# A change to a kernel

A Trainium2 kernel in raw Bass for eight cores. Each change is traced through the code before it is run; then its result is given, and at the end why.

## The inputs

From the reference program:

~~~python
D_MODEL = 1024
BATCH = 8
SEQ = 2048
DEPTH = 2
DEC_BATCH = 128
DEC_SEQ = 1
PAST_LEN = 16384
PAGE_SIZE = 128
N_MIXERS = 2
N_LAYERS_A = (DEPTH + 1) // 2
N_LAYERS_B = DEPTH // 2
D_FF = 2816
CONV_A_WIDTH = 31
CONV_B_WIDTH = 3
RMS_EPS = 1e-6
LN_EPS = 1e-5
FFN_RES_WEIGHT = 0.5
kernel_name = "hybrid_conformer_shortconv_decoder_step"
def setup_inputs(seed: int = 0) -> dict:
    key = jax.random.key(seed)
    ks = iter(jax.random.split(key, 32))
    f32 = jnp.float32
    D = D_MODEL
    def nrm(shape, scale):
        return jax.random.normal(next(ks), shape, f32) * scale
    def gain(shape):
        return 1.0 + 0.02 * jax.random.normal(next(ks), shape, f32)
    return {
        "x_prompt": nrm((BATCH, SEQ, D), 1.0),
        "x_sample": nrm((DEC_BATCH, DEC_SEQ, D), 1.0),
        "state_conv_a": nrm((N_LAYERS_A, DEC_BATCH, CONV_A_WIDTH - 1, D), 1.0),
        "state_conv_b": nrm((N_LAYERS_B, DEC_BATCH, CONV_B_WIDTH - 1, D), 1.0),
        "ffn1_norm": gain((DEPTH, D)),
        "ffn1_w_gate": nrm((DEPTH, D, D_FF), D ** -0.5),
        "ffn1_w_up": nrm((DEPTH, D, D_FF), D ** -0.5),
        "ffn1_w_down": nrm((DEPTH, D_FF, D), D_FF ** -0.5),
        "mix_norm": gain((DEPTH, D)),
        "ffn2_norm": gain((DEPTH, D)),
        "ffn2_w_gate": nrm((DEPTH, D, D_FF), D ** -0.5),
        "ffn2_w_up": nrm((DEPTH, D, D_FF), D ** -0.5),
        "ffn2_w_down": nrm((DEPTH, D_FF, D), D_FF ** -0.5),
        "final_norm": gain((D,)),
        "a_w_pw1": nrm((N_LAYERS_A, D, 2 * D), D ** -0.5),
        "a_b_pw1": nrm((N_LAYERS_A, 2 * D), 0.02),
        "a_w_dw": nrm((N_LAYERS_A, CONV_A_WIDTH, D), CONV_A_WIDTH ** -0.5),
        "a_b_dw": nrm((N_LAYERS_A, D), 0.02),
        "a_ln_g": gain((N_LAYERS_A, D)),
        "a_ln_b": nrm((N_LAYERS_A, D), 0.02),
        "a_w_pw2": nrm((N_LAYERS_A, D, D), D ** -0.5),
        "a_b_pw2": nrm((N_LAYERS_A, D), 0.02),
        "b_w_in": nrm((N_LAYERS_B, D, 3 * D), D ** -0.5),
        "b_w_conv": nrm((N_LAYERS_B, CONV_B_WIDTH, D), CONV_B_WIDTH ** -0.5),
        "b_w_out": nrm((N_LAYERS_B, D, D), D ** -0.5),
    }
~~~

## The kernel

This version passes the check below. Parts that the changes do not touch are left out, as marked.

~~~python
import collections
import contextlib
import numpy as np
import concourse.bass as bass
import concourse.mybir as mybir
from concourse.bass_utils import run_bass_kernel_spmd
F32 = mybir.dt.float32
BF16 = mybir.dt.bfloat16
U8 = mybir.dt.uint8
I16 = mybir.dt.int16
U32 = mybir.dt.uint32
AF = mybir.ActivationFunctionType
ALU = mybir.AluOpType
AX = mybir.AxisListType
NCORES = 8
D = 1024
DFF = 2816
SEQ = 2048
NSAMP = 16
TT = SEQ + NSAMP
KC = 8
CA_W = 31
CB_W = 3
TILES = [(0, 412), (412, 412), (824, 412), (1236, 412), (1648, 416)]
NT = len(TILES)
LASTP = SEQ - TILES[-1][0]
PW2_NEEDS = [(0,), (1,), (2,), (3,), (3, 4)]
CONV_TILES = [(0, 512), (512, 512), (1024, 512), (1536, 512), (2048, 16)]
FFN_GROUPS = [(0, 6), (6, 8), (14, 8)]
RMS_EPS = 1e-6
LN_EPS = 1e-5
C_FFN1N = (0, 8)
C_MIXN = (16, 24)
C_FFN2N = (32, 40)
C_FINN = 48
C_BPW1 = 56
C_BDW = 72
C_LNG = 80
C_LNB = 88
C_BPW2 = 96
C_WDW = 104
C_WCB = 352
C_ID32 = 376
C_EPS_RMS = 408
C_EPS_LN = 409
NCONST = 416
PH = 4
PW = SEQ // PH
JTAPS = [9, 9, 8, 8]
JOFF = [0, 9, 18, 26]
NTAP = 34
VPAD = 8
VW = VPAD + PW
NG = D // 32
DG_SLOTS = 3
NSLOT = 6
SLOT_ELEMS = 2048
HB_W = 2080
O_X = 0
O_XN = O_X + KC * TT * 4
O_HB = O_XN + KC * TT * 2
O_WR = O_HB + KC * HB_W * 2
O_CONST = O_WR + NSLOT * SLOT_ELEMS * 2
O_WQP = O_CONST + NCONST * 4
O_MASK = O_WQP + NG * NTAP * 4
O_ONES = O_MASK + 64
O_ST = O_ONES + 256
O_RS = O_ST + 4096
O_SQ = O_RS + 4096
O_S = O_SQ + 8192
O_CB = O_S
O_DG = O_CB + 16384
O_SM = O_DG + DG_SLOTS * 4 * 9 * 32 * 2
O_VLAST = O_SM
O_VS = O_VLAST + 1024
O_SA = O_VS + 512
O_SO = O_SA + 3840
O_TS = O_SO + 1920
O_CSB = O_TS + 128
O_QS = O_CSB + 512
O_U = O_S
O_T = O_U + 16384
O_SB = O_T + 8192
NPAIR = 2
HALVES = NPAIR
TW = TILES[0][1]
HW = TILES[NT - 1][1] // 2
O_TSUM = O_S
O_TSUM2 = O_TSUM + NPAIR * 4 * 4 * TW * 2
O_WSUM = O_TSUM2 + 3 * 4 * HW * 2
O_WSUM3 = O_WSUM + 4 * 1024
O_ACCB = max(O_SB + 4096, O_QS + 512, O_WSUM3 + 4 * 1024)
ARENA = O_ACCB + 1024
DMA_SCRATCH = 8192
NPLACE = 4
X_PIECES = [4, 2, 2, 1, 1]
SUM_AT = 3
NORMAL_ORDER = [(jj, ti) for jj in range(2) for ti in range(NT)]
FIRST_ORDER = [(0, 0), (0, 1), (1, 0), (1, 1), (0, 2), (1, 2), (0, 3), (1, 3), (0, 4), (1, 4)]
FFN_NORM = [0, 2, 3, 5]
FFN_FIRST_UPDATE = [0, 4, 7, 11]
PW2_UPDATE = 3
BOUT_UPDATE = 10
NORM_AFTER_UPDATE = {2: 1, 3: 2, 6: 3, 9: 4, 10: 5, 13: 6}
NORM_GAIN = [C_FFN1N[0], C_MIXN[0], C_FFN2N[0], C_FFN1N[1], C_MIXN[1], C_FFN2N[1], C_FINN]
FINAL = 6
CONV_ITEMS = [(q, c) for q in range(PH) for c in range(KC)]
NITEM = len(CONV_ITEMS)
class Signal:
    def __init__(self, by, name, step=1):
        self.by = by
        self.name = name
        self.step = step
        self.value = {}
        self.place = {}
    def bind(self, handle, clock):
        self.handle = handle
        self.total = 0
        self.clock = clock
    def up(self, *key):
        self.total += self.step
        self.clock[self.by] = self.clock.get(self.by, 0) + self.step
        assert self.value.setdefault(key, self.total) == self.total, (self.name, key)
        self.place[key] = self.clock[self.by]
        return self.handle, self.step
    def at(self, *key):
        return self, self.value.get(key, self.step), self.place.get(key, self.step)
class Waits:
    def __init__(self):
        self.covered = {}
    def new(self, *marks):
        out = []
        for mark in marks:
            if mark is None:
                continue
            sig, value, place = mark
            if self.covered.get(sig.by, 0) < place:
                self.covered[sig.by] = place
                out.append((sig.handle, value))
        return out
    def must(self, mark):
        sig, value, place = mark
        self.covered[sig.by] = max(self.covered.get(sig.by, 0), place)
        return sig.handle, value
def weight_units():
    def ffn(f):
        for j0, n in FFN_GROUPS:
            for j in range(j0, j0 + n, 2):
                yield f, "gate", j
                yield f, "up", j
            for mp in range(4):
                yield f, "down", j0, mp
    yield from ffn(0)
    for cp in range(4):
# ... lines 155 to 161 left out
        for kind in "chb":
# ... lines 163 to 166 left out
UNITS = list(weight_units())
class Order:
    def __init__(self):
        self.use_banks(6)
        self.next_stat = 0
        self.sums_ahead = collections.deque()
        self.sum_place = {}
        self.made = set()
        self.aside = collections.deque()
        self.next_st = 0
        self.later = collections.deque()
        self.sum_bank = {}
    def use_banks(self, n):
        self.banks = collections.deque(range(n))
    def bank(self):
        b = self.banks.popleft()
        self.banks.append(b)
        return b
    def stat(self):
        b = 6 + self.next_stat
        self.next_stat ^= 1
        return b
    def st(self):
        s = self.next_st
        self.next_st ^= 1
        return s
    def queue_norm(self, n, ti, rest=0):
        self.later.append((n, ti, -1))
        for _ in range(rest):
            self.later.append((n, ti, KC))
        for c in range(KC):
            self.later.append((n, ti, c))
# ... lines 199 to 213 left out
    def need(self, ti):
        while any(t == ti for (_, t, _) in self.later):
            yield from self.pump(1)
    def whole(self):
        yield from self.ffn(0)
        yield from self.mixer_a()
        yield from self.ffn(1)
        yield from self.ffn(2)
        yield from self.mixer_b()
        yield from self.ffn(3)
        while self.later:
            yield from self.pump(KC)
    def warm(self, n):
        if n:
            yield "warm", n, self.bank()
    def norm_in(self, ti, warm):
        bank = self.stat()
        self.sum_bank[0, ti] = bank
        npiece = KC // X_PIECES[ti]
        for c in range(KC):
            yield "in_sum", ti, c, bank
            if c % npiece == npiece - 1:
                yield from self.warm(warm[c // npiece])
        yield "in_sum_end", ti, bank
        yield "norm_root", 0, ti, bank
        for c in range(KC):
            yield "norm_apply", 0, ti, c, bank
    def products(self, f, j, ti):
        yield from self.need(ti)
        item = f, j, ti, self.bank(), self.bank()
        yield ("products",) + item
        return item
    def gate(self, item):
        yield ("gate",) + item + (self.st(),)
    def pair_done(self, f, j, last):
        yield "refill", (f, "gate", j - j % 2), last
        yield "refill", (f, "up", j - j % 2), last
# ... lines 251 to 275 left out
                    yield "square", 0, tt, c
            yield from self.pump(8 if i == 15 else 4)
            if i in sums:
                self.queue_norm(0, sums[i])
            if (j, ti) in ((1, 4), (3, 4), (5, 4)):
                yield from self.pair_done(0, j, ("products", 0, j, ti))
            if (j, ti) == (5, 2):
                self.h_sums(0, 0, 0)
            elif (j, ti) == (5, 3):
                self.h_sums(0, 0, 1)
            if (j, ti) == (1, 4):
                yield from self.next_sums()
            yield from self.spare(2 if ti == 4 and j > 3 else 1)
    def tiled_final_stage(self, kind, upd, key):
        nxt = NORM_AFTER_UPDATE[upd]
        for ti in range(NT):
            for m in range(KC):
                yield (kind,) + key + (m, ti, self.bank())
                yield "square", nxt, ti, m
                yield from self.pump(2 if nxt == FINAL and ti < NT - 1 else 1)
                if nxt != FINAL:
                    if m == SUM_AT and ti > 0:
                        self.queue_norm(nxt, ti - 1)
                elif 0 < ti < NT - 1 and m == 2:
                    self.queue_norm(nxt, ti - 1, 2)
                elif ti == NT - 1 and m == 1:
                    self.queue_norm(nxt, ti - 1, 1)
        self.queue_norm(nxt, NT - 1)
    def plain_pair(self, f, j):
        return j < (6 if f == 0 else 2)
    def plain_last_tile(self, f, j):
        return j < (6 if f == 0 else 4)
    def last_read(self, unit):
        f, kind, j = unit[:3]
        if kind == "down" or self.plain_last_tile(f, j) or j + 2 in (j0 for j0, _ in FFN_GROUPS):
            return 1
        return HALVES
    def start_sums(self, f):
        assert not self.sums_ahead
        self.nsum = 0
        for gi, (j0, n) in enumerate(FFN_GROUPS):
            for j in range(j0, j0 + n, 2):
                if not self.plain_pair(f, j):
                    self.sums_ahead.extend([(f, "gate", j), (f, "up", j)])
            if gi < len(FFN_GROUPS) - 1:
                self.sums_ahead.extend((f, "down", j0, mp) for mp in range(4))
    def next_sums(self, behind=None):
        if self.sums_ahead:
            unit = self.sums_ahead.popleft()
            self.sum_place[unit] = self.nsum % NPLACE
            self.nsum += 1
            yield "weight_sums", unit, self.sum_place[unit], self.nsum == 3, self.last_read(unit), behind
    def x_sums(self, f, gi, p, which):
        for i in which:
            self.aside.append(("x_sum", f, gi, p, i))
    def h_sums(self, f, gi, p):
        for i in (3, 1, 2, 4):
            self.aside.append(("h_sum", f, gi, p, i))
    def spare(self, n):
        for _ in range(n):
            if self.aside:
                self.made.add(self.aside[0])
                yield self.aside.popleft()
    def seven(self, i, unit, banks, gi, p):
        f = unit[0]
        if i in (1, 5, 6, 7, 4):
            kind = "h_sum" if unit[1] == "down" else "x_sum"
            for need in {5: [1], 6: [2], 7: [3], 4: [4]}.get(i, []):
                first = kind == "x_sum" and (need in (1, 3) or p == HALVES)
                assert (kind, f, 0 if first else gi, p, need) in self.made
        yield "seven", i, unit, banks, gi, p, self.sum_place[unit]
    def seven_products(self, f, j, p, release=False):
        gi = sum(j >= j0 for j0, _ in FFN_GROUPS) - 1
        ga, gb, ua, ub, gc, uc = [self.banks.popleft() for _ in range(6)]
        self.banks.extend((gb, ub, ga, gc, ua, uc))
        g = "gate", (ga, gb, gc), f, j, p
        u = "up", (ua, ub, uc), f, j, p
        ug = (f, "gate", j), (ga, gb, gc), gi, p
        uu = (f, "up", j), (ua, ub, uc), gi, p
        key = f, j, p
        hooks = 0 if p == HALVES else 1
        yield from self.seven(1, *ug)
        yield ("first_copy",) + g
        yield from self.seven(2, *ug)
        yield ("sum11",) + g
        yield from self.seven(1, *uu)
        yield ("first_copy",) + u
        yield from self.seven(2, *uu)
        yield ("sum11",) + u
        yield ("quarter", 0, 0, gb, ub, 0) + key
        yield from self.spare(hooks)
        yield from self.seven(6, *ug)
        yield ("second_copy",) + g
        yield from self.seven(5, *ug)
        yield from self.seven(6, *uu)
        yield ("second_copy",) + u
        yield from self.seven(7, *ug)
        yield ("third_copy",) + g
        yield ("sum22",) + g
        yield from self.seven(5, *uu)
        yield from self.seven(7, *uu)
        yield ("third_copy",) + u
        yield ("sum22",) + u
        yield ("quarter", 1, 1, gb, ub, 1) + key
        yield from self.spare(1)
        yield from self.seven(4, *ug)
        yield ("quarter_silu", 1, 0, ga, ua, 0) + key
        yield from self.seven(3, *ug)
        yield ("sum12",) + g
        yield ("quarter_silu", 0, 1, gc, uc, 1) + key
        if release:
            yield from self.next_sums()
        yield from self.seven(4, *uu)
        yield ("quarter_gate", 1, 0, ga, ua, 0) + key
        yield from self.spare(hooks)
        yield from self.seven(3, *uu)
        yield ("sum12",) + u
        yield ("quarter_gate", 0, 1, gc, uc, 1) + key
        yield from self.spare(1)
        if release:
            yield from self.next_sums()
    def seven_downs(self, f, gi, mp):
        a0, b0, a1, b1, c0, c1 = [self.banks.popleft() for _ in range(6)]
        self.banks.extend((b0, b1, c0, a0, c1, a1))
        banks = (a0, b0, c0), (a1, b1, c1)
        unit = f, "down", FFN_GROUPS[gi][0], mp
        last = gi, mp, banks
        for i, p, after in ((1, 0, "clone"), (1, 1, "clone"), (5, 0, "22c"), (2, 0, "11"), (6, 0, "12a"), (5, 1, "22c"), (2, 1, "11"),
                            (6, 1, "12a"), (7, 0, "22a"), (3, 0, "12c"), (7, 1, "22a"), (4, 0, "21"), (3, 1, "12c"), (4, 1, "21")):
            yield from self.seven(i, unit, banks[p], gi, p)
            yield "down_clone" if after == "clone" else "down_add", unit, gi, mp, p, banks[p], after
            if (i, p) in ((6, 1), (4, 1)):
                yield from self.spare(1)
    def ffn(self, f, hold=3):
        rate = 4 if f == 1 else 2
        self.start_sums(f)
        for gi, (j0, n) in enumerate(FFN_GROUPS):
            last = gi == len(FFN_GROUPS) - 1
            if f == 0 and gi == 0:
                yield from self.first_group()
            for j in range(j0, j0 + n, 2):
                if f == 0 and gi == 0:
                    continue
                if j == 0:
                    yield from self.next_sums()
                    yield from self.next_sums()
                    for it, (jj, ti) in enumerate(FIRST_ORDER):
                        item = yield from self.products(f, jj, ti)
                        yield from self.gate(item)
                        yield from self.pump(rate if it < hold else max(rate, 3), hold=it < hold)
                        if it == 3:
                            self.x_sums(f, 0, 0, (3, 1, 2, 4))
                        yield from self.spare(1)
                    yield from self.pair_done(f, j + 1, ("products", f, j + 1, NT - 1))
                    yield from self.next_sums()
                    self.x_sums(f, 0, 1, (3, 1, 2, 4))
                    continue
                turn = not last and j + 2 == j0 + n
                yield from self.seven_products(f, j, 0)
                if turn:
                    self.h_sums(f, gi, 0)
                elif j > 2:
                    yield from self.seven_products(f, j, 1)
                if j == 2:
                    for jj in range(2):
                        item = yield from self.products(f, j + jj, NT - 1)
                        yield from self.gate(item)
                        yield from self.spare(2)
                    self.x_sums(f, 0, HALVES, (3, 1, 2, 4))
                else:
                    yield from self.seven_products(f, j, HALVES, release=not turn)
                if j == 2 or turn:
                    yield from self.seven_products(f, j, 1, release=not turn)
                yield from self.pair_done(f, j, ("seven", (f, "up", j), self.last_read((f, "up", j)), 3))
                if turn:
                    self.h_sums(f, gi, 1)
            if not last:
                def last_tile(ms, n=1):
                    for m in ms:
                        yield "down", f, gi, m, NT - 1, self.bank()
                        yield from self.spare(n)
                yield from last_tile(range(4))
                yield from self.spare(8)
                for _ in range(2):
                    yield from self.next_sums(("h", f, gi))
                for mp in range(4):
                    if f == 0 and gi == 0 and mp in (1, 2):
                        self.x_sums(0, 0, mp - 1, (3, 1))
                    yield from self.seven_downs(f, gi, mp)
                    if mp < 2:
                        yield "refill", (f, "down", j0, mp), ("seven", (f, "down", j0, mp), 1, 4)
                    if mp < 3:
                        yield from self.next_sums()
                self.x_sums(f, gi + 1, 0, (2, 4))
                yield from last_tile(range(4, 6))
                yield "refill", (f, "down", j0, 2), ("down", f, gi, 5, NT - 1)
                yield from last_tile(range(6, 8))
                yield "refill", (f, "down", j0, 3), ("down", f, gi, 7, NT - 1)
                self.x_sums(f, gi + 1, 1, (2, 4))
                yield from self.next_sums(("x", f, gi + 1))
                if f == 0 and gi == 0:
                    self.x_sums(0, 0, HALVES, (3, 1, 2, 4))
            else:
                if f == 0:
                    yield ("taps_load",)
                yield from self.tiled_final_stage("down", FFN_FIRST_UPDATE[f] + gi, (f, gi))
                for mp in range(4):
                    yield "refill", (f, "down", j0, mp), ("down", f, gi, KC - 1, NT - 1)
    def ln_vector(self, q, c):
        i0 = q * KC
# ... lines 486 to 492 left out
        elif c in (5, 7):
            yield "z_mean", i0 + (4 if c == 5 else 6)
        elif c in (6, 8):
            yield "z_root", i0 + (4 if c == 6 else 6)
    def ln_scalar(self, q, c):
        if c == 2:
            yield "ln_root", q
        elif c in (3, 4, 6, 8):
            yield "z_silu", q * KC + {3: 0, 4: 2, 6: 4, 8: 6}[c]
    def mixer_a(self):
# ... lines 503 to 522 left out
        update = None
        for i, (q, c) in enumerate(CONV_ITEMS):
            b = self.bank()
            yield "conv", i, b
            if 3 <= i + 2 < NITEM:
                yield "taps", i + 2
            if update is not None:
                yield update
                update = None
# ... lines 532 to 597 left out
    def in_proj(self, kind, c, ti):
        yield from self.need(ti)
        b = self.bank()
        yield "in_proj", kind, c, ti, b
        return b
    def y_stage(self, c):
        for ti in range(NT):
            b = yield from self.in_proj("b", c, ti)
            yield "y", c, ti, b
# ... lines 607 to 634 left out
def ring_slots():
    slots = {u: i for i, u in enumerate(UNITS[:NSLOT])}
    coming = collections.deque(UNITS[NSLOT:])
    follows = {}
    for step in Order().whole():
        if step[0] == "refill" and coming:
            slots[coming[0]] = slots[step[1]]
            follows[step[1]] = coming.popleft()
    assert not coming
    return slots, follows
SLOT, FOLLOWS = ring_slots()
def build_program():
    signals = {}
    emit(bass.Bass("TRN2", target_bir_lowering=False, dynamic_dma_scratch_size=DMA_SCRATCH), signals)
    nc = bass.Bass("TRN2", target_bir_lowering=False, dynamic_dma_scratch_size=DMA_SCRATCH)
    emit(nc, signals)
    return nc
def emit(nc, signals):
    def din(name, shape):
        return nc.dram_tensor(name, list(shape), F32, kind="ExternalInput").ap()
    def dout(name, shape):
        return nc.dram_tensor(name, list(shape), F32, kind="ExternalOutput").ap()
# ... lines 657 to 660 left out
    sB = din("sB", [D, NSAMP * 2])
    w_f1g = din("ffn1_w_gate", [2, D, DFF])
    w_f1u = din("ffn1_w_up", [2, D, DFF])
    w_f1d = din("ffn1_w_down", [2, DFF, D])
    w_f2g = din("ffn2_w_gate", [2, D, DFF])
    w_f2u = din("ffn2_w_up", [2, D, DFF])
    w_f2d = din("ffn2_w_down", [2, DFF, D])
    w_pw1 = din("a_w_pw1", [D, 2 * D])
    w_pw2 = din("a_w_pw2", [D, D])
# ... lines 670 to 676 left out
    vb = nc.dram_tensor("vb", [D, SEQ], BF16, kind="Internal").ap()
# ... lines 678 to 683 left out
    arena = es.enter_context(nc.sbuf_tensor("arena", [128, ARENA], U8))
    psum = es.enter_context(nc.psum_tensor("ps", [128, 8, 512], F32))
    def view(off, shape, dt):
        isz = 4 if dt in (F32, U32) else 2
        n = int(np.prod(shape))
        v = arena[:, off:off + n * isz].bitcast(dt)
        if len(shape) == 2:
            return v.rearrange("p (a b) -> p a b", a=shape[0])
        if len(shape) == 3:
            return v.rearrange("p (a b c) -> p a b c", a=shape[0], b=shape[1])
        return v
    X = view(O_X, [KC, TT], F32)
    XN = view(O_XN, [KC, TT], BF16)
    HB = view(O_HB, [KC, HB_W], BF16)
    WR = view(O_WR, [NSLOT, SLOT_ELEMS], BF16)
    CONST = view(O_CONST, [NCONST], F32)
    ONES = view(O_ONES, [128], BF16)
    ST = view(O_ST, [2, 512], F32)
    RS = view(O_RS, [2, 512], F32)
    SQ = view(O_SQ, [KC, 512], BF16)
    SQF = view(O_SQ, [4, 512], F32)
    TSUM = view(O_TSUM, [NPAIR * 4 * 4, TW], BF16)
    TSUM2 = view(O_TSUM2, [3 * 4, HW], BF16)
    SQA = view(O_HB + 4 * HB_W * 2, [7, 512], F32)
    SQ0 = view(O_CB, [8, 512], F32)
    ACCB0 = view(O_HB + 4 * HB_W * 2 + 14336, [512], BF16)
    ACCB3 = view(O_RS + 3072, [512], BF16)
    ACCB = view(O_ACCB, [512], BF16)
    CB = view(O_CB, [KC, 512], F32)
    WQP = view(O_WQP, [NG, NTAP], U32)
    WQP16 = view(O_WQP, [NG * NTAP, 2], BF16)
    WQF = view(O_DG, [NG * NTAP], F32)
    MASK32 = view(O_MASK, [16], U32)
    MASK16 = view(O_MASK, [32], I16)
    DGW = view(O_DG, [DG_SLOTS * 4, 9, 32], BF16)
    DGW32 = view(O_DG, [DG_SLOTS * 4, 9, 16], U32)
    V4 = view(O_HB, [NG, VW], BF16)
    VST = view(O_CB, [4, SEQ], BF16)
    VLAST = view(O_VLAST, [KC, 8, PH], F32)
    VS = view(O_VS, [KC, NSAMP], F32)
    SA = view(O_SA, [2, NSAMP, 30], F32)
    SO = view(O_SO, [NSAMP, 30], F32)
    TA_S = view(O_TS, [NSAMP], F32)
    TB_S = view(O_TS + 64, [NSAMP], F32)
    CSB = view(O_CSB, [KC, NSAMP], F32)
    CBB_S = view(O_QS, [KC, NSAMP], BF16)
    CQ_S = view(O_QS + 256, [KC, NSAMP], BF16)
    UR = view(O_U, [2, SEQ], F32)
    TR_A = view(O_T, [SEQ], F32)
    US = view(O_SB, [KC, NSAMP], F32)
    TSS = view(O_SB + 512, [KC, NSAMP], F32)
    UBL = view(O_SB + 1024, [KC, 2], F32)
    SBO = view(O_SB + 1088, [KC, NSAMP * 2], F32)
    SBI = view(O_SB + 2112, [KC, NSAMP * 2], F32)
    TAS = view(O_SB + 3136, [NSAMP], F32)
    TBS = view(O_SB + 3200, [NSAMP], F32)
    SBI4 = SBI.rearrange("p c (s k) -> p c s k", k=2)
    SBO4 = SBO.rearrange("p c (s k) -> p c s k", k=2)
    C4 = view(O_SQ, [2, 512], F32)
    CBB = XN[:, 0:4, 1536:2048]
    CQ = XN[:, 4:8, 1536:2048]
    MV = view(O_SQ + 4096, [2, 512], F32)
    ID32 = CONST[:, C_ID32:C_ID32 + 32]
    WDW = CONST[:, C_WDW:C_WDW + KC * CA_W].rearrange("p (c k) -> p c k", c=KC)
    WCB = CONST[:, C_WCB:C_WCB + KC * CB_W].rearrange("p (c k) -> p c k", c=KC)
    def weight_sum(place, i, rows=4):
        off = (O_WQP, O_WSUM, O_RS, O_WSUM3)[place] + i * 1024
        return view(off, [rows, 128], BF16)
    def pair_of_tiles(p):
        t0 = TILES[2 * p][0]
        w = pair_width(p)
        return [slice(t0, t0 + w), slice(t0 + w, t0 + 2 * w)]
    def pair_width(p):
        return HW if p == HALVES else TW
    def x_sum(p, i):
        if i == 1:
            return XN[:, 0:4, pair_of_tiles(p)[1]]
        if p == HALVES:
            n = {3: 0, 2: 1, 4: 2}[i] * 4
            return TSUM2[:, n:n + 4, :]
        n = (p * 4 + {3: 0, 2: 1, 4: 2}[i]) * 4
        return TSUM[:, n:n + 4, :]
    def h_sum(p, i, rows):
        if i == 1:
            return HB[:, 0:rows, pair_of_tiles(p)[1]]
        n = (p * 4 + {2: 1, 4: 2, 3: 3}[i]) * 4
        return TSUM[:, n:n + rows, :]
    def ccol(c0, n=1):
        return CONST[:, c0:c0 + n]
    clock = {}
    def signal(by, name, step=1):
        sig = signals.setdefault(name, Signal(by, name, step))
        sig.bind(es.enter_context(nc.semaphore(name)), clock)
        return sig
    def landing(name):
        return signal(name, name, 16)
    consts_in = landing("consts_in")
    taps_in = landing("taps_in")
    x_in = {(ti, j): landing("x_in%d_%d" % (ti, j)) for ti in range(NT) for j in range(X_PIECES[ti])}
    half_in = [landing("half_in%d" % v) for v in range(2)]
# ... lines 784 to 793 left out
    produced = signal("pe", "produced")
    sevened = signal("pe", "sevened")
    downed = signal("pe", "downed")
    norm_summed = signal("pe", "norm_summed")
# ... lines 798 to 803 left out
    bouted = signal("pe", "bouted")
    behind = {"products": produced, "seven": sevened, "down": downed, "pw1": pw1ed, "pw2": pw2ed, "in_proj": projected, "bout": bouted}
    in_squared = signal("act", "in_squared")
    squared = signal("act", "squared")
# ... lines 808 to 810 left out
    copied = signal("act", "copied")
# ... lines 812 to 849 left out
    def slot_view(u):
        rows = dict(FFN_GROUPS)[u[2]] if len(u) == 4 else KC
        return WR[:, SLOT[u], 0:rows * 256].rearrange("p (a b) -> p a b", a=rows)
    def unit_source(u):
        def columns(w, c0):
            return w[:, c0:c0 + 256].rearrange("(k p) f -> p k f", p=128)
# ... lines 856 to 865 left out
        if u[1] == "up":
            return columns(w_up[u[0]], u[2] * 128)
        r0, rows = u[2], dict(FFN_GROUPS)[u[2]]
        return w_down[u[0]][r0 * 128:(r0 + rows) * 128, u[3] * 256:u[3] * 256 + 256].rearrange("(r p) f -> p r f", p=128)
    def tile_gated(f, j, ti):
        marks = [gated.at(f, j, ti)]
        if ti == NT - 1 and not Order().plain_last_tile(f, j):
            marks.append(gated.at(f, j, 2 * HALVES + 1))
        return marks
    def x_piece(ti, c):
        return x_in[ti, c * X_PIECES[ti] // KC].at(0)
    def x_before(upd, m, ti):
        return updated.at(upd - 1, m, ti) if upd > 0 else x_piece(ti, m)
    def x_of_norm(n, ti, c):
        for upd, after in NORM_AFTER_UPDATE.items():
            if after == n:
                return updated.at(upd, c, ti)
        return x_piece(ti, c)
    def load_x(e, ti):
        t0, w = TILES[ti]
        n = KC // X_PIECES[ti]
        for j in range(X_PIECES[ti]):
            e.dma_start(out=X[:, j * n:(j + 1) * n, t0:t0 + w], in_=xsrc[:, j * n:(j + 1) * n, t0:t0 + w]).then_inc(*x_in[ti, j].up(0))
    def split_norm(n, ti):
        return n == FINAL and ti == NT - 1
    def on_pool(n, ti, c):
        return split_norm(n, ti) and c < 2 or n == FINAL and ti == NT - 2 and c >= KC - 2
    def root_of(n, ti, bank):
        return psum[:, bank, 0:TILES[ti][1]]
    def pool_root(ti):
        return (RS if ti == NT - 1 else ST)[:, 1, 0:TILES[ti][1]]
    def halves(ti):
        h = TILES[ti][1] // 2
        return [slice(0, h), slice(h, 2 * h)]
    def norm_ring(n):
        return {0: SQ0, 2: SQA}.get(n, SQF)
    def norm_acc(n, ti):
        if n == 0 and ti == 3:
            return ACCB3
        if n == 2 and ti % 2 == 0:
            return ACCB0
        return ACCB
    def cslot(i):
        s_ = i % 12
        if s_ < 8:
            return CB[:, s_, :]
        return ST[:, s_ - 8, :] if s_ < 10 else C4[:, s_ - 10, :]
    def cpair(i):
        s_ = i % 12
        if s_ < 8:
            return CB[:, s_:s_ + 2, :]
        return ST if s_ == 8 else C4
    def ln_banks(q):
        return (6, 7) if q % 2 == 0 else (4, 5)
    def t_of(c):
        return TR_A if c < KC - 1 else UR[:, c % 2 ^ 1, :]
    def prompt_part(ti):
        return TILES[ti][1] if ti < NT - 1 else LASTP
    def tensor(e):
        waits = Waits()
        new, must = waits.new, waits.must
        freed = {}
        def group(b, w, terms, done, onto=False):
            for k, (lhs, rhs, marks) in enumerate(terms):
                early = new(*marks)
                for x in early[:-1]:
                    e.wait_ge(*x)
                mm = e.matmul(psum[:, b, 0:w], lhs, rhs, start=(k == 0 and not onto), stop=(k == len(terms) - 1),
                              skip_group_check=onto)
                for x in early[-1:]:
                    mm._wait_ge(*x)
            if done is not None:
                mm.then_inc(*done)
        def xn_terms(unit, half, n, ti, first):
            t0, w = TILES[ti]
            wv = slot_view(unit)
            return [(wv[:, k, half * 128:half * 128 + 128], XN[:, k, t0:t0 + w],
                     (first if k == 0 else []) + [applied.at(n, ti, k)]) for k in range(KC)]
        def unit_mark(unit, half=1):
            if unit in UNITS[0:2] and half == 0:
                return half_in[UNITS.index(unit)].at(0)
            return unit_in[SLOT[unit]].at(unit)
        for x in new(ones_set.at(0)):
            e.wait_ge(*x)
        for what, *a in Order().whole():
# ... lines 951 to 983 left out
            elif what == "seven":
                i, unit, (ba, bb, bc), gi, p, place = a
                f, kind, j = unit[:3]
                n0, n1 = pair_of_tiles(p)
                w = pair_width(p)
                wv = slot_view(unit)
                if kind == "down":
                    r = dict(FFN_GROUPS)[j] // 2
                    of = HB
                    summed_at = [None] + [h_summed.at(f, gi, p, t) for t in range(1, 5)]
# ... lines 994 to 996 left out
                else:
                    r = 4
                    of = XN
                    summed_at = [None] + [x_summed.at(f, 0 if t in (1, 3) or p == HALVES else gi, p, t) for t in range(1, 5)]
                    columns = [None] + [x_sum(p, t) for t in range(1, 5)]
                    q = f, j, p, kind
                    ready = {6: [copied.at(*q, 1)], 7: [copied.at(*q, 2)], 4: [copied.at(*q, 3)], 3: [quarter_summed.at(*q, 22)]}.get(i, [])
                if i == 1:
                    b, left, right = ba, wv[:, 0:r, 0:128], of[:, 0:r, n0]
                    marks = [unit_mark(unit), freed.get(ba)]
                    if kind == "down":
                        n = dict(FFN_GROUPS)[j]
                        marks += [freed.get(bb), gated.at(f, j + n - 2, 2 * p), gated.at(f, j + n - 1, 2 * p)]
                elif i == 2:
                    b, left, right = bb, wv[:, r:2 * r, 0:128], of[:, r:2 * r, n0]
                    marks = [] if kind == "down" else [freed.get(bb)]
                elif i == 3:
                    b, left, right = bc, weight_sum(place, 3, r), of[:, r:2 * r, n1]
                    marks = [weight_summed.at(unit, 3)]
                elif i == 4:
                    b, left, right = ba, wv[:, r:2 * r, 128:256], columns[4]
                    marks = [summed_at[4]]
                elif i == 5:
                    b, left, right = bc, weight_sum(place, 0, r), columns[1]
                    marks = [weight_summed.at(unit, 0), summed_at[1], freed.get(bc)]
                elif i == 6:
                    b, left, right = ba, weight_sum(place, 1, r), columns[2]
                    marks = [weight_summed.at(unit, 1), summed_at[2]]
                else:
                    b, left, right = ba, weight_sum(place, 2, r), columns[3]
                    marks = [weight_summed.at(unit, 2), summed_at[3]]
                group(b, w, [(left[:, k, :], right[:, k, :], marks + ready if k == 0 else []) for k in range(r)],
                      sevened.up(unit, p, i), onto=i in (3, 4, 6, 7) or kind == "down" and i == 2)
                if kind == "down" and i == 4:
                    upd = FFN_FIRST_UPDATE[f] + gi
                    m = 2 * unit[3]
                    freed[ba] = updated.at(upd, m + 1, 2 * p)
                    freed[bb] = updated.at(upd, m, 2 * p)
                    freed[bc] = updated.at(upd, m, 2 * p + 1)
                elif kind != "down" and i == 3:
                    by = silued if kind == "gate" else gated
                    freed[ba] = by.at(f, j + 1, 2 * p)
                    freed[bb] = by.at(f, j + 1, 2 * p + 1)
                    freed[bc] = by.at(f, j, 2 * p + 1)
            elif what == "down":
                f, gi, m, ti, b = a
                t0, w = TILES[ti]
                j0, n = FFN_GROUPS[gi]
                ud = (f, "down", j0, m // 2)
                wv = slot_view(ud)
                first = [freed.get(b)] + tile_gated(f, j0 + n - 2, ti) + tile_gated(f, j0 + n - 1, ti) + [unit_mark(ud)]
                group(b, w, [(wv[:, jj, m % 2 * 128:m % 2 * 128 + 128], HB[:, jj, t0:t0 + w], first if jj == 0 else [])
                             for jj in range(n)], downed.up(f, gi, m, ti))
# ... lines 1050 to 1145 left out
    def scalar(e):
        waits = Waits()
        new, must = waits.new, waits.must
# ... lines 1149 to 1157 left out
        for what, *a in Order().whole():
# ... lines 1159 to 1206 left out
            elif what == "norm_root":
# ... lines 1208 to 1211 left out
                e.activation(out=RS[:, 0, 0:w], in_=psum[:, bank, 0:w], func=AF.Ln, scale=1.0 / D, bias=ccol(C_EPS_RMS))._wait_ge(
                    *must(norm_summed.at(n, ti) if n or ti > 2 else in_summed.at(ti))).then_inc(*logged.up("rms", n, ti))
                for x in new(x_of_norm(n, ti, KC - 1)):
                    e.wait_ge(*x)
# ... lines 1216 to 1243 left out
            elif what in ("first_copy", "second_copy", "third_copy"):
# ... lines 1245 to 1251 left out
                e.activation(out=SQF[:, row, 0:w], in_=psum[:, ba, 0:w], func=AF.Copy)._wait_ge(
                    *must(sevened.at((f, kind, j), p, i))).then_inc(*copied.up(*q, n))
                copy_read[row] = quarter_summed.at(*q, {1: 11, 2: 12, 3: 22}[n])
            elif what == "down_clone":
                unit, gi, mp, p, (ba, bb, bc), after = a
                e.activation(out=psum[:, bb, 0:TW], in_=psum[:, ba, 0:TW], func=AF.Copy)._wait_ge(
                    *must(sevened.at(unit, p, 1))).then_inc(*cloned.up(unit, p))
            elif what in ("quarter", "quarter_silu"):
                m, n, bg, bu, s, f, j, p = a
# ... lines 1261 to 1352 left out
    def vector(e):
        waits = Waits()
        new, must = waits.new, waits.must
# ... lines 1356 to 1358 left out
        for what, *a in Order().whole():
# ... lines 1360 to 1381 left out
            elif what == "gate":
                f, j, ti, bg, bu, s = a
                t0, w = TILES[ti]
                jj = j - max(j0 for j0, _ in FFN_GROUPS if j0 <= j)
                e.tensor_tensor(out=HB[:, jj, t0:t0 + w], in0=ST[:, s, 0:w], in1=psum[:, bu, 0:w], op=ALU.mult)._wait_ge(
                    *must(silued.at(f, j, ti))).then_inc(*gated.up(f, j, ti))
            elif what == "x_sum":
# ... lines 1389 to 1396 left out
                if i == 1:
                    last_plain = (f, 5 if f == 0 else 3, NT - 1) if p == HALVES else (f, 5 if f == 0 else 1, 2 * p + 1)
                    for x in new(produced.at(*last_plain), x_summed.at(f, 0, p, 3)):
                        e.wait_ge(*x)
                if gi > 0:
                    for x in new(sevened.at((f, "down", FFN_GROUPS[gi - 1][0], 3), p, 6 if i == 2 else 4)):
                        e.wait_ge(*x)
                if i in (2, 4):
# ... lines 1405 to 1409 left out
            elif what == "h_sum":
                f, gi, p, i = a
                j0, n = FFN_GROUPS[gi]
                r = n // 2
                n0, n1 = pair_of_tiles(p)
                if i == 3:
                    for x in new(gated.at(f, j0 + n - 2, 2 * p + 1), gated.at(f, j0 + n - 1, 2 * p + 1),
                                 sevened.at((f, "down", FFN_GROUPS[gi - 1][0], 3), p, 7) if gi else None):
                        e.wait_ge(*x)
                elif i == 1:
                    for x in new(gated.at(f, j0 + n - 1, 2 * p), h_summed.at(f, gi, p, 3)):
                        e.wait_ge(*x)
                elif (f, gi) != (0, 0):
                    for x in new(sevened.at((f, "up", j0 + n - 2), p, 6 if i == 2 else 4)):
                        e.wait_ge(*x)
                if i in (2, 4):
# ... lines 1426 to 1430 left out
            elif what == "down_add":
# ... lines 1432 to 1436 left out
                b = {"11": bb, "22c": bc, "12c": bc}.get(part, ba)
                ready = sevened.at(unit, p, {"11": 2, "22c": 5, "12c": 3, "12a": 6, "22a": 7, "21": 4}[part])
                before = {"12c": part_added.at(unit, p, "12a"), "22a": part_added.at(unit, p, "22c")}.get(part, x_before(upd, m, ti))
                done = [part_added.up(unit, p, part)] if part in ("12a", "22c") else [updated.up(upd, m, ti)]
# ... lines 1441 to 1445 left out
            elif what in ("sum11", "sum22", "sum12"):
# ... lines 1447 to 1450 left out
                if what == "sum11":
                    out, other, ready, mark, n = bb, bb, sevened.at(unit, p, 2), copied.at(*q, 1), 11
                elif what == "sum22":
                    out, other, ready, n = bb, bc, copied.at(*q, 3), 22
                    mark = (silued if kind == "gate" else gated).at(f, j, 2 * p)
                else:
                    out, other, ready, mark, n = bc, bc, sevened.at(unit, p, 3), copied.at(*q, 2), 12
                w = pair_width(p)
                for x in new(mark):
# ... lines 1460 to 1462 left out
            elif what in ("quarter", "quarter_gate"):
                m, n, bg, bu, s, f, j, p = a
                ti = 2 * p + n
                w = pair_width(p)
                jj = j + m - max(j0 for j0, _ in FFN_GROUPS if j0 <= j)
                up = sevened.at((f, "up", j), p, 4) if (m, n) == (1, 0) else quarter_summed.at(f, j, p, "up", 10 * m + n + 11)
                for x in new(up):
                    e.wait_ge(*x)
                e.tensor_tensor(out=HB[:, jj, pair_of_tiles(p)[n]], in0=ST[:, s, 0:w], in1=psum[:, bu, 0:w], op=ALU.mult)._wait_ge(
                    *must(silued.at(f, j + m, ti))).then_inc(*gated.up(f, j + m, ti))
            elif what == "down":
                f, gi, m, ti, b = a
                t0, w = TILES[ti]
# ... lines 1476 to 1587 left out
            elif what == "short_conv":
                (c,) = a
                u = UR[:, c % 2, :]
                TR = t_of(c)
# ... lines 1592 to 1625 left out
    def gpsimd(e):
        waits = Waits()
        new, must = waits.new, waits.must
# ... lines 1629 to 1631 left out
        ln_read = [None] * 4
        place_read = [None] * NPLACE
        def load_unit(u):
            e.dma_start(out=slot_view(u), in_=unit_source(u)).then_inc(*unit_in[SLOT[u]].up(u))
# ... lines 1636 to 1648 left out
        for what, *a in Order().whole():
            if what == "square":
# ... lines 1651 to 1664 left out
                out = norm_acc(n, ti) if last else acc
                own_acc = norm_acc(n, ti) is not ACCB
                for x in new(squared.at(n, ti, m - 1), squared.at(n, ti, m), added.at(n, ti, m - 1) if m > 1 else tile_added,
                             acc_read.get(own_acc) if last else None):
# ... lines 1669 to 1680 left out
            elif what == "norm_sum":
                n, ti, bank = a
                acc_read[norm_acc(n, ti) is not ACCB] = norm_summed.at(n, ti)
            elif what == "refill":
                unit, last = a
# ... lines 1686 to 1689 left out
            elif what == "weight_sums":
                unit, place, first_there, last_p, behind_sums = a
                f, kind, j = unit[:3]
                if unit == (1, "gate", 2):
# ... lines 1694 to 1698 left out
                if first_there:
                    for x in new(rooted.at("rms", FFN_NORM[f], NT - 1), norm_summed.at(0, 3)):
                        e.wait_ge(*x)
                if behind_sums is not None:
                    for x in new({"h": h_summed, "x": x_summed}[behind_sums[0]].at(*behind_sums[1:], NPAIR - 1, 4)):
                        e.wait_ge(*x)
                for x in new(place_read[place], unit_in[SLOT[unit]].at(unit)):
                    e.wait_ge(*x)
                r = dict(FFN_GROUPS)[j] // 2 if kind == "down" else 4
                wv = slot_view(unit)
                s0, s1, s2, s3 = (weight_sum(place, i, r) for i in range(4))
                a11, a21 = wv[:, 0:r, 0:128], wv[:, 0:r, 128:256]
                a12, a22 = wv[:, r:2 * r, 0:128], wv[:, r:2 * r, 128:256]
                e.tensor_tensor(out=s0, in0=a21, in1=a22, op=ALU.add).then_inc(*weight_summed.up(unit, 0))
                e.tensor_tensor(out=s2, in0=a11, in1=a21, op=ALU.subtract).then_inc(*weight_summed.up(unit, 2))
                e.tensor_tensor(out=s1, in0=s0, in1=a11, op=ALU.subtract)._wait_ge(
                    *must(weight_summed.at(unit, 0))).then_inc(*weight_summed.up(unit, 1))
                e.tensor_tensor(out=s3, in0=a12, in1=s1, op=ALU.subtract)._wait_ge(
                    *must(weight_summed.at(unit, 1))).then_inc(*weight_summed.up(unit, 3))
                place_read[place] = sevened.at(unit, last_p, 3)
            elif what == "ln_square":
                (i,) = a
                r = i % 4
                for x in new(evicted.at(i), ln_read[r]):
                    e.wait_ge(*x)
                if i % 2 == 1:
                    e.tensor_tensor(out=CBB[:, r, :], in0=cslot(i - 1), in1=cslot(i), op=ALU.add)
                e.tensor_tensor(out=CQ[:, r, :], in0=cslot(i), in1=cslot(i), op=ALU.mult).then_inc(*ln_squared.up(i))
                ln_read[r] = ln_summed.at(i)
            elif what == "sample_squares":
                for x in new(sample_conved.at(KC - 1, 3)):
                    e.wait_ge(*x)
                e.tensor_copy(out=CBB_S, in_=CSB)
                e.tensor_tensor(out=CQ_S, in0=CSB, in1=CSB, op=ALU.mult).then_inc(*sample_squared.up(0))
    def sync(e):
        waits = Waits()
        new = waits.new
        load_x(e, 0)
        e.dma_start(out=CONST, in_=consts).then_inc(*consts_in.up(0))
        for what, *a in Order().whole():
            if what == "taps_load":
                for x in new(sevened.at((0, "up", DFF // 128 - 2), HALVES, 3)):
                    e.wait_ge(*x)
                e.dma_start(out=WQF, in_=wq).then_inc(*taps_in.up(0))
            elif what == "state_in":
                (c,) = a
                for x in new(sevened.at((0, "up", DFF // 128 - 2), HALVES, 3)):
                    e.wait_ge(*x)
                e.dma_start(out=SA[:, c].rearrange("p s k -> p (s k)"), in_=sA[c * 128:(c + 1) * 128, :]).then_inc(*sa_in[c].up(c))
            elif what == "pw1":
                c, ti, ba, bg, s = a
                if ti == NT - 1:
                    for x in new(v_made.at(c, ti, "tile"), v_zeroed.at(0)):
                        e.wait_ge(*x)
                    e.dma_start(out=vb[c * 128:(c + 1) * 128, :], in_=VST[:, c % 4, :]).then_inc(*relay_out[c].up(0))
            elif what == "sample_conv":
                (c,) = a
                for x in new(state_shifted.at(c, 1)):
                    e.wait_ge(*x)
                e.dma_start(out=nas[c * 128:(c + 1) * 128, :], in_=SO.rearrange("p s k -> p (s k)")).then_inc(*nas_out.up(c))
                if c + 2 < KC:
                    for x in new(state_shifted.at(c, 0)):
                        e.wait_ge(*x)
                    e.dma_start(out=SA[:, c % 2].rearrange("p s k -> p (s k)"), in_=sA[(c + 2) * 128:(c + 3) * 128, :]).then_inc(
                        *sa_in[c % 2].up(c + 2))
            elif what == "relay_in":
                (c,) = a
                vbc = vb[c * 128:(c + 1) * 128, :].rearrange("(g r) (q t) -> q r g t", g=4, q=PH)
                for x in new(relay_out[c].at(0)):
                    e.wait_ge(*x)
                for q in range(PH):
                    e.dma_start(out=V4[32 * q:32 * q + 32, c * 4:c * 4 + 4, VPAD:VW], in_=vbc[q]).then_inc(*relay_in[c].up(q))
            elif what == "nap":
                for x in new(v_made.at(KC - 1, NT - 1, "last")):
                    e.wait_ge(*x)
                e.dma_start(out=nap.rearrange("(c p) k -> p c k", p=128),
                            in_=VLAST.rearrange("p c t q -> p c (t q)")[:, :, 2:32]).then_inc(*states_out.up("nap"))
            elif what == "b_start":
                for x in new(downed.at(2, 2, KC - 1, NT - 1)):
                    e.wait_ge(*x)
# ... lines 1779 to 1786 left out
            elif what == "norm_apply":
                n, ti, c, bank = a
                t0, w = TILES[ti]
                if split_norm(n, ti) and c >= KC - 2:
                    for x in new(applied.at(n, ti, c)):
                        e.wait_ge(*x)
                    e.dma_start(out=ydst[:, c, t0:t0 + w], in_=X[:, c, t0:t0 + w]).then_inc(*stored.up("y", ti, c))
                elif n == FINAL and c % 2 == 1 and not (ti == NT - 1 and c in (1, 5)):
                    for x in new((pool_applied if on_pool(n, ti, c) else applied).at(n, ti, c)):
                        e.wait_ge(*x)
                    e.dma_start(out=ydst[:, c - 1:c + 1, t0:t0 + w], in_=X[:, c - 1:c + 1, t0:t0 + w]).then_inc(*stored.up("y", ti, c))
        e.wait_ge(stored.handle, max(stored.value.values()))
        e.wait_ge(nas_out.handle, max(nas_out.value.values()))
        e.wait_ge(states_out.handle, max(states_out.value.values()))
    with nc.Block() as block:
        block.tensor(tensor)
# ... lines 1803 to 1809 left out
    def fm(v):
        return np.asarray(v, f).reshape(KC, 128).T
# ... lines 1812 to 1830 left out
def _pack_taps(inp):
    f = np.float32
    wdw = np.asarray(inp["a_w_dw"][0], f)
    out = np.zeros((PH, 32, NG, NTAP), f)
    for p in range(PH):
        for j in range(JTAPS[p]):
            for q in range(PH):
                k = CA_W - 1 - p - PH * j + q
                if 0 <= k < CA_W:
                    out[q, :, :, JOFF[p] + j] = wdw[k].reshape(NG, 32).T
    return out.reshape(128, NG * NTAP)
def _phases(a):
    return a.reshape(SEQ // PH, PH, D).transpose(1, 0, 2).reshape(SEQ, D)
def _times(a):
    return a.reshape(PH, SEQ // PH, D).transpose(1, 0, 2).reshape(SEQ, D)
_NC_CACHE = []
def _run(inp, trace=False):
    if not _NC_CACHE:
        _NC_CACHE.append(build_program())
    nc = _NC_CACHE[0]
# ... lines 1851 to 1898 left out
~~~

## The check

Each version is built for the chip and then run in the instruction-level simulator with its race detector on. The run must end, and the outputs must be finite and agree with the reference within bounds. A version can fail by a data race, a semaphore race, a deadlock, NaN or inf, wrong values, a read of memory that it has not written, or a refusal by the build. The simulator fills memory that was never written with NaN and refuses most reads of bytes that still belong to an earlier tile. The race detector takes semaphore waits and drains, with what follows from them, as order. Queue order serves between TensorE's matmuls and transposes, except in the row-tile case below; on another engine it does not order a compute instruction's write after an earlier compute instruction's read, whatever the distance. It also counts as data races, when nothing orders them, two engines on one PSUM bank and 32-partition quadrant, reads included; two matmuls from different row tiles of one tiling mode into one bank and quadrant; and two Pool instructions in which different Q7 cores both read or both write the same 16 partitions, the cores being counted from each operand's start partition. A wait on an engine's compute instruction covers its earlier compute instructions. Most reads of SBUF or PSUM bytes last written under another tensor's name are refused, padding included.

## Change 1, to the kernel above

~~~diff
--- before.py
+++ after.py
@@ -88,11 +88,10 @@
 O_TSUM = O_S
 O_TSUM2 = O_TSUM + NPAIR * 4 * 4 * TW * 2
 O_WSUM = O_TSUM2 + 3 * 4 * HW * 2
-O_WSUM3 = O_WSUM + 4 * 1024
-O_ACCB = max(O_SB + 4096, O_QS + 512, O_WSUM3 + 4 * 1024)
+O_ACCB = max(O_SB + 4096, O_QS + 512, O_WSUM + 4 * 1024)
 ARENA = O_ACCB + 1024
 DMA_SCRATCH = 8192
-NPLACE = 4
+NPLACE = 3
 X_PIECES = [4, 2, 2, 1, 1]
 SUM_AT = 3
 NORMAL_ORDER = [(jj, ti) for jj in range(2) for ti in range(NT)]
@@ -306,10 +305,7 @@
     def plain_last_tile(self, f, j):
         return j < (6 if f == 0 else 4)
     def last_read(self, unit):
-        f, kind, j = unit[:3]
-        if kind == "down" or self.plain_last_tile(f, j) or j + 2 in (j0 for j0, _ in FFN_GROUPS):
-            return 1
-        return HALVES
+        return HALVES if (unit[0], unit[2]) == (0, FFN_GROUPS[1][0]) and unit[1] != "down" else 1
     def start_sums(self, f):
         assert not self.sums_ahead
         self.nsum = 0
@@ -434,7 +430,8 @@
                 yield from self.seven_products(f, j, 0)
                 if turn:
                     self.h_sums(f, gi, 0)
-                elif j > 2:
+                late = (f, j) == (0, FFN_GROUPS[1][0])
+                if late:
                     yield from self.seven_products(f, j, 1)
                 if j == 2:
                     for jj in range(2):
@@ -443,8 +440,8 @@
                         yield from self.spare(2)
                     self.x_sums(f, 0, HALVES, (3, 1, 2, 4))
                 else:
-                    yield from self.seven_products(f, j, HALVES, release=not turn)
-                if j == 2 or turn:
+                    yield from self.seven_products(f, j, HALVES, release=late)
+                if not late:
                     yield from self.seven_products(f, j, 1, release=not turn)
                 yield from self.pair_done(f, j, ("seven", (f, "up", j), self.last_read((f, "up", j)), 3))
                 if turn:
@@ -747,7 +744,7 @@
     WDW = CONST[:, C_WDW:C_WDW + KC * CA_W].rearrange("p (c k) -> p c k", c=KC)
     WCB = CONST[:, C_WCB:C_WCB + KC * CB_W].rearrange("p (c k) -> p c k", c=KC)
     def weight_sum(place, i, rows=4):
-        off = (O_WQP, O_WSUM, O_RS, O_WSUM3)[place] + i * 1024
+        off = (O_WQP, O_WSUM, O_RS)[place] + i * 1024
         return view(off, [rows, 128], BF16)
     def pair_of_tiles(p):
         t0 = TILES[2 * p][0]
~~~

### Trace

1. The diff, hunk by hunk.
 - Layout: `O_WSUM3` goes, `O_ACCB` falls by up to 4096 bytes, `NPLACE` goes from 4 to 3.
 - `last_read`: HALVES (2) only for the gate and up units of (f, j) = (0, 6), otherwise 1.
 - `ffn`: the early `seven_products(f, j, 1)` before HALVES now runs only for `late` = (0, 6).
 - `ffn`: HALVES releases only when `late`; every other pair ends with p = 1, which releases unless it is a turn.
 - `weight_sum`: three offsets, `O_WQP`, `O_WSUM`, `O_RS`.

2. Layout in bytes from O_S. TSUM is 2*4*4 = 32 rows of 412*2 = 824 bytes, 0 to 26368. TSUM2 is 12 rows of 416, to 31360. O_WSUM runs to 35456. `O_SB + 4096` is 24576 + 4096 = 28672. O_QS is 31232, so `O_QS + 512` is 31744. O_ACCB becomes 35456, clear of all of them. The arena shrinks, so space is no question.

3. Do three places still suffice? f = 0: `start_sums` lists 4 downs, 8 units for j = 6..12, 4 downs, 8 units for j = 14..20. The printed call in `first_group` makes d0 (place 0); part of that method is left out. The two calls before `seven_downs` make d1 (1) and d2 (2). After mp = 0, d3 takes place 0, whose last reader is d0 at p = 1, `seven` 3, already issued on PE. After mp = 1, (gate 6) takes 1; after mp = 2, (up 6) takes 2; then (gate 8) takes 0 behind d3.

4. Middle trip, j = 6 (late): the order is p = 0, 1, HALVES, and the release sits in HALVES. After gate's `seven` 3, (up 8) goes to place 1, and Pool waits `sevened.at((0,"gate",6), 2, 3)`, matching `last_read` = 2. (gate 10) then takes place 2 behind (up 6). At j = 8 the order is p = 0, HALVES, 1, the release is in p = 1, and `last_read` is 1: (up 10) takes 0 and (gate 12) takes 1. j = 10 gives (up 12) place 2 and d0 place 0. The turn at j = 12 releases nothing; d1 and d2 then take 1 and 2. Each reuse waits for a read earlier in PE order, so no cycle forms on these counts.

5. f = 1: three units, (gate 2), (up 2), (gate 4), in 0, 1, 2. j = 2 releases in p = 1: (up 4) takes 0 and d0 takes 1. The turn at j = 4 keeps its order p = 0, HALVES, 1. d1 and d2 take 2 and 0 behind (gate 4) and (up 4) at p = 1. The `nsum == 3` test still falls on place 2 = O_RS, and the wait on `norm_summed.at(0, 3)` protects ACCB3 at O_RS + 3072. Closed by `place_read[place] = sevened.at(unit, last_p, 3)`.

6. Does O_RS collide with a norm root at the end of an ffn? The root after it waits `norm_summed`, a PE increment that follows the last `seven` in PE order, and MATMULs complete in program order, as the Trainium skill's TensorE page says. Closed by that wait.

7. Are the x sums ready when HALVES moves forward? For (0, 6) the order is unchanged. For f = 1 at j = 6 HALVES needs `(f, 0, HALVES, need)`, queued at j = 2, and `seven` carries `summed_at`. The p = 1 products come later than before, so their sums have more hooks, not fewer. No early read there.

8. PSUM banks: `freed[ba] = by.at(f, j + 1, 2 * p)` and its neighbours are set by the same step that pops the banks, so the rotation follows any order of p. Plain `down` of tile 4 waits `tile_gated`, which names index 2*HALVES + 1 = 5 for non-plain pairs. These marks do not depend on which p is last.

9. Which waits elsewhere name the last product of an ffn by its p? In `sync`, `taps_load` has `for x in new(sevened.at((0, "up", DFF // 128 - 2), HALVES, 3))`, that is, unit (0, "up", 20), p = 2, i = 3. Then `e.dma_start(out=WQF, in_=wq)`. `state_in` has the same wait. The diff leaves both alone. Before the change, j = 20 ran p = 0, 1, HALVES, so that mark was the last `seven` of the ffn. Now j = 20 is not late: the order is p = 0, HALVES, 1, and fourteen `seven` steps of p = 1 follow the mark.

10. Do the bytes overlap with what p = 1 reads? WQF starts at O_DG = O_CB + 16384, so O_S + 16384, and holds 32*34*4 = 4352 bytes, up to 20736. `x_sum(1, i)` uses n = (4 + {3:0, 2:1, 4:2})*4:
 - i = 3: rows 16..19, bytes 13184 to 16480.
 - i = 2: rows 20..23, bytes 16480 to 19776.
 - i = 4: rows 24..27, bytes 19776 to 23072.
 WQF therefore covers all of `x_sum(1, 2)`, the tail of `x_sum(1, 3)` and the head of `x_sum(1, 4)`. `seven` 6, 7 and 4 of p = 1 read exactly those as moving operands, for gate 20 and up 20.

11. Does something else order the DMA behind p = 1? The step `("taps_load",)` is yielded after all pairs, but that is only the order of the walk; the sync queue skips the `seven` steps and waits on nothing except the quoted mark. Earlier on that queue are only loads. Tensor has no counter-wait that would hold the DMA. So after up 20's HALVES `seven` 3 the DMA may write while PE still has 56 matmuls over p = 1 to run. Nothing closes this.

12. `state_in` writes SA from O_S + 24832 to 28672. That touches rows 30 and 31 (h_sum 3 of p = 1, read in the earlier downs) and part of TSUM2, read by HALVES. Its stale wait still covers these reads, so the fault is in `taps_load` only.

13. Of the left-out parts, `first_group`, `mixer_a` and the rest of `gpsimd` cannot supply an order for the DMA, whose whole branch is printed. The race is present on every schedule, because no semaphore connects the DMA to the p = 1 reads. Wrong products of p = 1 could follow, but the detector meets the unordered write first. The forecast is a data race between the WQF load and TensorE's reads of TSUM for pair 1.

Verdict before the run: it fails with a data race (chance of passing: 4 in 100).

### Result

The version failed with a data race.

~~~text
RaceCondition: Single-core race (core 0)
READ(arena) without proper synchronization with prior op WRITE(arena) that updates taps_in to 16, but this READ only waited on taps_in >= 0. The prior op is SDMA packets on HWDGE queue of SP (qSPDynamicHW) engines 0,1,2,3,4,5,6,7,8,9,10,11,12,13,14,15 (#5 on engine 0).
Prior Instruction I-22556 :  SP DMACopy out=[dt.float32@arena_set+49008:[[54032, 128], [1, 1088]]] in=[dt.float32@wq_set:[[1088, 128], [1, 1088]]] queue=qSPDynamicHW mode=Copy oob_is_err=True cce_op=AluOpType.bypass single_packet=False ant_dge_precooked=True  update:S[taps_in]+=16
Current Instruction I-2468 :  PE Matmult wait:S[copied]>=139 out=[dt.float32@ps_set+512:[[4096, 128], [1, 412]]] in=[dt.bfloat16@arena_set+98064:[[108064, 128], [1, 412]], dt.bfloat16@arena_set+106016:[[108064, 128], [1, 128]]] start_tensor_calc=False stop_tensor_calc=False tile_size=(128, 128) tile_position=(0, 0) 
~~~

## Trying a fix

Steps 9 to 11 found this. `arena_set+49008` (float32) is WQF; `arena_set+98064` (bfloat16) is O_S + 16480, `x_sum(1, 2)`, and `copied>=139` is gate 20's first copy for p = 1. A repair must wait for p = 1; `state_in` carries the same stale mark.

~~~diff
--- before.py
+++ after.py
@@ -1735,10 +1735,10 @@
         for what, *a in Order().whole():
             if what == "taps_load":
-                for x in new(sevened.at((0, "up", DFF // 128 - 2), HALVES, 3)):
+                for x in new(sevened.at((0, "up", DFF // 128 - 2), 1, 3)):
                     e.wait_ge(*x)
                 e.dma_start(out=WQF, in_=wq).then_inc(*taps_in.up(0))
             elif what == "state_in":
                 (c,) = a
-                for x in new(sevened.at((0, "up", DFF // 128 - 2), HALVES, 3)):
+                for x in new(sevened.at((0, "up", DFF // 128 - 2), 1, 3)):
                     e.wait_ge(*x)
                 e.dma_start(out=SA[:, c].rearrange("p s k -> p (s k)"), in_=sA[c * 128:(c + 1) * 128, :]).then_inc(*sa_in[c].up(c))
~~~

The mark now names up 20's last `seven` of p = 1, the last of the whole ffn, so a PE wait on it covers every gate and up read of TSUM and TSUM2. PE needs no taps before that point, so no cycle arises, and no space changes. The remaining risk is a left-out branch that still names HALVES as last, or a reuse of three places that the first race hid; steps 3 to 6 make the latter unlikely. Chance of passing: 87 in 100.

The patched version passed the check.

The run confirms that `taps_load` had to wait for p = 1 (the patched version was not run on a chip). The patch cures the race. It gives up the overlap of the WQF load with p = 1 and keeps the reordering and the three places. The `state_in` hunk was not tested alone. It likely emits no wait of its own, since `taps_load` waits on that queue first; the order of the two rests on the left-out `mixer_a`. The printed code shows no other place to mend.

## Why change 1 failed

Engines run in parallel and synchronize only through semaphores, as the Trainium skill's overview says; a wait on an engine's compute instruction covers its earlier compute instructions, as the check's statement says, not its later ones. Before the change HALVES came last in pair 20, so the one mark covered p = 1 as well. A chip could be harmed too: the taps can land on sums not yet read. That corruption was not run.

The trace in hindsight. The real cause was reached. Steps 9 to 11 decided it: the stale HALVES mark, the overlap of bytes and the lack of another wait on the sync queue.

Step 8 is false in "set by the same step that pops the banks": `seven_products` pops them, while `freed` is set in `tensor` at `i == 3`. Its conclusion does not suffer.

Step 3 rests on the partly left-out `first_group`; the pass supports its place counts, and the failing matmul read its weights from place 1, where the rotation puts gate 20. Step 12 holds: `state_in` overlaps only reads that its old mark covered. The patched version passed, which settles the banks and sums of steps 7 and 8 for the checker.

To carry over. When a change reorders the last pieces of a phase, look in every other engine's queue for waits that name the old last piece, and compare the bytes they release with what every piece now placed after the old mark still reads or writes.
